# A change to a kernel

A Trainium2 kernel in raw Bass. Each change is traced through the code before it is run; then its result is given, and at the end why.

## The inputs

From the reference program:

~~~python
D_MODEL = 2048
BATCH = 1
SEQ = 256
DEPTH = 1
RMS_EPS = 1e-6
ATTN_HEADS = 16
ATTN_HEAD_DIM = 128
Q_LORA = 512
KV_LORA = 256
IDX_HEADS = 16
IDX_DIM = 64
INDEX_TOPK = 256
Q_BLOCK = 128
SSM_EXPAND = 2
SSM_INNER = SSM_EXPAND * D_MODEL
SSM_HEAD_DIM = 64
SSM_HEADS = SSM_INNER // SSM_HEAD_DIM
SSM_GROUPS = 8
SSM_HEADS_PER_GROUP = SSM_HEADS // SSM_GROUPS
SSM_STATE = 128
SSM_CONV = 4
SSM_CONV_DIM = SSM_INNER + 2 * SSM_GROUPS * SSM_STATE
SSM_CHUNK = 256
PEER_HEADS = 8
PEER_NKEYS = 128
PEER_EXPERTS = PEER_NKEYS * PEER_NKEYS
PEER_KEY_DIM = 128
PEER_TOPK = 16
PEER_BLOCK = 128
IN_WIDTHS = (Q_LORA, KV_LORA, IDX_DIM, IDX_HEADS, SSM_INNER, SSM_CONV_DIM, SSM_HEADS, D_MODEL, D_MODEL)
IN_WIDTH = sum(IN_WIDTHS)
IN_OFFSETS = tuple(int(o) for o in np.cumsum(IN_WIDTHS)[:-1])
kernel_name = "hybrid_dsa_mamba2_peer_block"
_drawn_inputs = setup_inputs
def setup_inputs(seed: int = 0) -> dict:
    key = jax.random.key(seed)
    ks = jax.random.split(key, 26)
    L = DEPTH
    f32 = jnp.float32
    def nrm(k, shape, fan_in):
        return jax.random.normal(k, shape, f32) * (fan_in ** -0.5)
    def gain(k, n):
        return 1.0 + 0.02 * jax.random.normal(k, (L, n), f32)
    dt0 = jnp.exp(jax.random.uniform(ks[13], (L, SSM_HEADS), f32, minval=float(np.log(1e-3)), maxval=float(np.log(1e-1))))
    return {
        "x": jax.random.normal(ks[0], (BATCH, SEQ, D_MODEL), f32),
        "g_norm1": gain(ks[1], D_MODEL),
        "w_in": nrm(ks[2], (L, D_MODEL, IN_WIDTH), D_MODEL),
        "g_cq": gain(ks[3], Q_LORA),
        "g_ckv": gain(ks[4], KV_LORA),
        "w_uq": nrm(ks[5], (L, Q_LORA, ATTN_HEADS * ATTN_HEAD_DIM), Q_LORA),
        "w_ukv": nrm(ks[6], (L, KV_LORA, ATTN_HEADS * 2 * ATTN_HEAD_DIM), KV_LORA),
        "g_qn": gain(ks[7], ATTN_HEAD_DIM),
        "g_kn": gain(ks[8], ATTN_HEAD_DIM),
        "w_iq": nrm(ks[9], (L, Q_LORA, IDX_HEADS * IDX_DIM), Q_LORA),
        "w_o_attn": nrm(ks[10], (L, ATTN_HEADS * ATTN_HEAD_DIM, D_MODEL), ATTN_HEADS * ATTN_HEAD_DIM),
        "conv_w": nrm(ks[11], (L, SSM_CONV, SSM_CONV_DIM), SSM_CONV),
        "conv_b": 0.02 * jax.random.normal(ks[12], (L, SSM_CONV_DIM), f32),
        "dt_bias": dt0 + jnp.log(-jnp.expm1(-dt0)),
        "a_log": jnp.log(jax.random.uniform(ks[14], (L, SSM_HEADS), f32, minval=1.0, maxval=16.0)),
        "d_skip": 1.0 + 0.1 * jax.random.normal(ks[15], (L, SSM_HEADS), f32),
        "g_ssm": gain(ks[16], SSM_INNER),
        "w_o_ssm": nrm(ks[17], (L, SSM_INNER, D_MODEL), SSM_INNER),
        "w_out": nrm(ks[18], (L, D_MODEL, D_MODEL), D_MODEL),
        "g_norm2": gain(ks[19], D_MODEL),
        "w_peer_q": nrm(ks[20], (L, D_MODEL, PEER_HEADS * 2 * PEER_KEY_DIM), D_MODEL),
        "peer_keys": nrm(ks[21], (L, PEER_HEADS, 2, PEER_NKEYS, PEER_KEY_DIM), PEER_KEY_DIM),
        "peer_u": nrm(ks[22], (L, PEER_EXPERTS, D_MODEL), D_MODEL),
        "peer_v": nrm(ks[23], (L, PEER_EXPERTS, D_MODEL), PEER_HEADS),
    }
def setup_inputs(seed=0):
    import zlib
    import numpy as np
    out = dict(_drawn_inputs(seed))
    spreads = {}
    factors = {'g_cq': 3.142,
     'g_ckv': 5.605,
     'g_qn': 6.281,
     'g_kn': 7.519,
     'g_ssm': 16.726,
     'conv_b': 3.958,
     'g_norm2': 7.468}
    for name, (base, spread) in spreads.items():
        noise = np.random.default_rng([zlib.crc32(name.encode()), seed]).standard_normal(out[name].shape)
        drawn = base * np.exp(spread * noise) if base else spread * noise
        out[name] = __import__('jax').numpy.asarray(drawn.astype(out[name].dtype))
    for name, factor in factors.items():
        out[name] = (out[name] * factor).astype(out[name].dtype)
    return out
~~~

## The kernel

This version passes the check below. Parts that the changes do not touch are left out, as marked.

~~~python
from contextlib import ExitStack
import concourse.bass as bass
from concourse import mybir
ALU = mybir.AluOpType
ACT = mybir.ActivationFunctionType
AX = mybir.AxisListType
F32 = mybir.dt.float32
F32R = mybir.dt.float32r
I32 = mybir.dt.int32
U32 = mybir.dt.uint32
P = 128
BANK = 512
# ... lines 13 to 20 stand in the diff
EPS = 1e-6
RSQRT_MAGIC = float(0x5F3759DF)
class Steps:
    def __init__(self, eng, sem):
        self.eng, self.sem, self.n, self.offset = eng, sem, 0, 0
# ... lines 26 to 31 left out
    def wait_apart(self, passed):
        self.wait()
        self.eng.sem_inc(passed, 1)
    def enter(self, index, per_trip, first=0):
        self.n -= first * per_trip
        self.start, self.per = self.n, per_trip
        self.offset, self.first = index * per_trip, first
    def leave(self, trips):
        assert self.n - self.start == self.per, (self.n - self.start, self.per)
        self.n, self.offset = self.start + self.per * (trips + self.first), 0
def hybrid_block(nc, x, g_norm1, w_in, g_cq, g_ckv, w_uq, w_ukv, g_qn, g_kn, w_iq, w_o_attn,
                 conv_w, conv_b, dt_bias, a_log, d_skip, g_ssm, w_o_ssm, w_out,
                 g_norm2, w_peer_q, peer_keys, peer_u, peer_v, out):
    T, D = x.shape[1], x.shape[2]
    NT = T // P
    KC = D // P
# ... lines 48 to 51 left out
    IDXD = w_iq.shape[2] // IDXH
    TOPK = T // 4
    SH = dt_bias.shape[1]
    INNER = g_ssm.shape[1]
    SG = 8
    GH = SH // SG
    SHD = INNER // SH
# ... lines 59 to 62 left out
    PH = peer_keys.shape[1]
    NK = peer_keys.shape[3]
    PK = 16
# ... lines 66 to 75 left out
    KP = KC // PIECE_KC
# ... lines 77 to 91 left out
    top = [(nc.sbuf_base + 63) // 64 * 64]
    most = [0]
    def sb(name, shape, dtype=F32):
        size = 4
        for s in shape[1:]:
            size *= s
        t = nc.alloc_sbuf_tensor_at(name, shape, dtype, offset=top[0])
        top[0] += (size + 31) // 32 * 32
        most[0] = max(most[0], top[0])
        return t
    ident = sb("ident", [P, P])
# ... lines 103 to 127 left out
    r_bc = top[0]
    bc_t = sb("bc_t", [P, 2 * SG, T])
    r_after_bc = top[0]
# ... lines 131 to 155 left out
    top[0] = r_qi
# ... lines 157 to 159 left out
    top[0] = r_attn_end
# ... lines 161 to 163 left out
    top[0] = r_after_bc
# ... lines 165 to 169 left out
    top[0] = r_attn_end
    ckvn = sb("ckvn", [P, NT, KVL])
    kidx2 = sb("kidx2", [P, NT, 2, IDXD])
    sp = sb("sp", [P, 8, NT * SH])
    x_junk2 = sb("x_junk2", [P, D])
    qi_lo = sb("qi_lo", [P, IDXH * IDXD // P, T], F32R)
    top[0] = r_after_bc
# ... lines 177 to 179 left out
    r_after_y = top[0]
# ... lines 181 to 187 left out
    x_tok = sb("x_tok", [P, NT, BANK])
    top[0] -= 2 * 4 * 4 * T
    y_skip = sb("y_skip", [P, NT, BANK])
    top[0] += 4 * NT * BANK
# ... lines 192 to 197 stand in the diff
    keys = sb("keys", [P, 2 * PH, P])
    top[0] = r_keys
    h2 = sb("h2", [P, NT, D])
    keys_t = sb("keys_t", [P, 2 * PH, NK])
    r_late = top[0]
    top[0] = r_bc
    gain2 = sb("gain2", [P, D])
    sq2 = sb("sq2", [P, NT, BANK])
    top[0] -= 4 * NT * BANK
    qp = sb("qp", [P, 2, 4, T])
# ... lines 208 to 241 stand in the diff
        acc = [ctx.enter_context(nc.psum_tensor(f"acc{i}", [P, 2, BANK], F32)) for i in "AB"]
        A, B = acc
        small = ctx.enter_context(nc.psum_tensor("small", [P, 2, BANK], F32))
        pair_d = ctx.enter_context(nc.psum_tensor("pair_d", [P, 2, BANK], F32))
# ... lines 246 to 251 left out
        small_full = sem("small_full")
        small_free_act = sem("small_free_act")
        small_free_dve = sem("small_free_dve")
# ... lines 255 to 262 left out
        pool_passed = sem("pool_passed")
# ... lines 264 to 293 left out
        yb_ready = sem("yb_ready")
        gated_a = sem("gated_a")
        mixed = sem("mixed")
        rstd2_ready = sem("rstd2_ready")
# ... lines 298 to 312 stand in the diff
        U_first = 9
        U_idx = U_first + 4
        U_cum = U_idx + IDXH
        U_attn = U_cum + 1
# ... lines 317 to 320 left out
        G_U, G_ACT, G_DVE = 12, 10, 2
        sf_act_g, sf_dve_g = sf_act_j + J * J_ACT, sf_dve_j + J * J_DVE
        U_late = U_ssm + SG * G_U
        sf_act_l, sf_dve_l = sf_act_g + SG * G_ACT, sf_dve_g + SG * G_DVE
# ... lines 325 to 330 left out
        af_dve_l, af_act_l = af_dve_g + 5 * SG, af_act_g + 2 * SG
        N_CONSTS = 7
        CQ_AT = (4, 5)
        FIRST_TOP = KP
# ... lines 335 to 343 stand in the diff
                    + sum(m % RING == k % RING and m <= k for m in gates))
        class At:
            def __init__(self, k, index=0, per=0):
                self.k, self.index, self.per = k, index, per
            def plus(self, n):
                return At(self.k + n, self.index, self.per)
            def count(self, add=0):
                return self.index * self.per + (self.k + add) if self.per else self.k + add
            def landed(self):
                loads, per = self.k // RING + 1, self.per // RING
                loads += min(max(self.k // RING + 1 - KP // RING, 0), KP // RING)
                if self.per == G_P:
                    trip, k = divmod(self.k - n_ssm, G_P)
                    loads += gate_loads(trip, k)
                    per += gate_loads(1, 0)
                elif self.k >= n_wout:
                    loads += gate_loads(SG, 0)
                return self.index * (per * 16) + loads * 16 if self.per else loads * 16
# ... lines 362 to 364 left out
        def done(eng, at):
            eng.wait_ge(w_used, at.count(1))
        block = ctx.enter_context(nc.Block())
        @block.sync
        def _(sp):
            for t in range(NT):
                sp.dma_start(x_sb[:, t, :], x[0, t * P:(t + 1) * P, :]).then_inc(x_landed[t], 16)
            def piece(n, local, w, row0, col0, width=BANK):
                slot = local % RING
                if not (isinstance(n, int) and n < RING):
                    sp.wait_ge(lo_split, n - RING + 1)
                src = w[0, bass.ds(row0, PIECE_KC * P), bass.ds(col0, width)]
                sp.dma_start(w_raw[:, slot, :, 0:width],
                             src.rearrange("(k p) n -> p k n", p=P)).then_inc(raw_landed[slot], 16)
# ... lines 379 to 381 left out
            def gate_block(n, local, g):
                for j in range(KP):
                    slot = (local + j) % RING
                    sp.wait_ge(lo_split, n + j - RING + 1)
                    half = BANK // 2
                    for b in range(2):
                        src = w_in[0, j * PIECE_KC * P:(j + 1) * PIECE_KC * P,
                                   bass.ds(g * half + (c_gate + b * D), half)]
                        sp.dma_start(w_raw[:, slot, :, b * half:(b + 1) * half],
                                     src.rearrange("(k p) n -> p k n", p=P)).then_inc(raw_landed[slot], 16)
            full_block(n_first, 0, w_in, c_cq, QL)
            for j in range(KP):
                n = n_first + KP + j
                piece(n, n, w_in, j * PIECE_KC * P, c_ckv, IN2 - SH)
                src = w_in[0, j * PIECE_KC * P:(j + 1) * PIECE_KC * P, c_dt:c_dt + SH]
                sp.dma_start(w_raw[:, n % RING, :, IN2 - SH:IN2],
                             src.rearrange("(k p) n -> p k n", p=P)).then_inc(raw_landed[n % RING], 16)
            for i, v in enumerate((dt_bias, a_log, d_skip)):
                sp.dma_start(steps_bc[:, i, :], v[0:1, :].broadcast_to([P, SH])).then_inc(steps_landed, 16)
# ... lines 401 to 413 left out
            with sp.Fori(0, SG) as g:
# ... lines 415 to 419 left out
                    for k in range(2):
                        piece(n + 3 * KP + 2 * d + k, 2 * d + k, w_o_ssm, g * BANK + k * PIECE_KC * P, d * BANK)
            for base, w in ((n_wout, w_out), (n_pq, w_peer_q)):
# ... lines 423 to 430 stand in the diff
        def _(pool):
            steps = Steps(pool, pool_step)
            def select(t, pattern, base, channel, fill):
# ... lines 434 to 436 left out
            steps.mark(pool.memset(ident[:, :], 0.0))
# ... lines 438 to 454 left out
            pool.tensor_copy(ident_r[:, :], ident[:, :]).then_inc(consts, 1)
# ... lines 456 to 461 left out
            pool.wait_ge(small_free_dve, 1)
            with pool.Fori(0, J) as j:
                pool.wait_ge(acc_free_dve, j * J_AD + af_dve_j)
                pool.tensor_copy(conv_g[:, :, :], taps[:, :, bass.ds(j * 4 + XC, 4)]).then_inc(conv_g_ready, 1)
            pool.wait_ge(steps_landed, 48)
            pool.wait_ge(da_lo, 1)
            pool.wait_ge(small_free_dve, sf_dve_j)
# ... lines 469 to 474 left out
            with pool.Fori(0, SG) as g:
                pool.wait_ge(small_free_dve, g * G_DVE + sf_dve_g)
                pool.tensor_copy(conv_g[:, :, :], taps[:, :, bass.ds(g * 4, 4)]).then_inc(group_ready, 1)
                pool.tensor_copy(bc_g[:, :, :], bc_pairs[:, :, bass.ds(g, 1), :].rearrange("p k g t -> p k (g t)")).then_inc(group_ready, 1)
                pool.tensor_copy(per_head_g[:, :, :], per_head[:, :, bass.ds(g * GH, GH)]).then_inc(group_ready, 1)
                pool.tensor_copy(da_g[:, :, :], da_split[:, :, bass.ds(g * GH, GH)].bitcast(F32)).then_inc(group_ready, 1)
                pool.tensor_copy(gain_g[:, :], columns[:, bass.ds(g * 4 + (5 * CC + KC), 4)]).then_inc(group_ready, 1)
                pool.wait_ge(group_ready, g * 5 + 5)
                pool.wait_ge(small_free_act, g * G_ACT + (sf_act_g + G_ACT))
# ... lines 484 to 492 left out
            for d in range(4):
                cols = slice(d * BANK, (d + 1) * BANK)
                pool.wait_ge(acc_free_dve, af_dve_l - 4 + d + 1)
                steps.mark(pool.tensor_tensor(yb[:, :, cols], yb[:, :, cols], gate_b[:, :, cols], ALU.mult))
                steps.wait()
                pool.tensor_tensor(ya[:, :, cols], ya[:, :, cols], yb[:, :, cols], ALU.add).then_inc(mixed, 1)
            pool.wait_ge(small_free_dve, sf_dve_l)
            pool.wait_ge(acc_free_dve, af_dve_l)
            for t in range(NT):
# ... lines 502 to 532 stand in the diff
                slot = at.k % RING
                act.wait_ge(raw_landed[slot], at.landed())
                if at.per or at.k >= RING:
                    act.wait_ge(w_used, at.count(1 - RING))
                w = width_of(at)
                act.activation(w_hi[:, slot, :, 0:w], w_raw[:, slot, :, 0:w], ACT.Copy).then_inc(hi_split, 1)
            def tick(at):
                if at.per or at.k + AHEAD < n_all:
                    split(at.plus(AHEAD))
            def full(u):
                act.wait_ge(small_full, u + 1)
# ... lines 544 to 564 left out
            act.activation(x_junk2[:, :], x_sb[:, 1, :], ACT.Square, accum_out=ss[:, 1:2]).then_inc(x_squared, 1)
            act.wait_ge(x_rstd, 1)
            act.activation(x_sb[:, 1, :], x_sb[:, 1, :], ACT.Copy, scale=rstd[:, 1:2]).then_inc(xn_ready, 1)
            def x1_turn(r):
                if r % 2 == 0:
                    d = r // 2
                    act.wait_ge(acc_free_dve, af_dve_l + d + 1)
                    for t in range(NT):
                        act.activation(sq2[:, t, :], x1[:, t, d * BANK:(d + 1) * BANK], ACT.Square,
                                       accum_out=ss[:, 8 + 4 * t + d:9 + 4 * t + d]).then_inc(x1_squared, 1)
# ... lines 575 to 583 left out
            for n in range(2 * KP + 4):
# ... lines 585 to 587 left out
                if n == KP - 1:
                    done(act, At(n))
                    for t in range(NT):
                        act.activation(sq_flat[:, t * BANK:t * BANK + QL], A[:, t, 0:QL], ACT.Square,
                                       accum_out=ss[:, t:t + 1]).then_inc(squared, 1)
# ... lines 593 to 595 left out
                if n == 2 * KP - 1:
                    done(act, At(n))
                    act.wait_ge(acc_free_dve, 1)
                    for t in range(NT):
                        act.activation(sq_flat[:, t * BANK:t * BANK + KVL], B[:, t, 0:KVL], ACT.Square,
                                       accum_out=ss[:, t:t + 1]).then_inc(squared, 1)
# ... lines 602 to 626 left out
            with act.Fori(0, J) as j:
# ... lines 628 to 636 left out
                for k in range(2):
                    tick(at(2 + k))
                    done(act, at(2 + k))
                    ps = (A if k == 0 else B)[:, :, :].rearrange("p t (h n) -> p t h n", h=2)
# ... lines 641 to 654 left out
                for h in range(4):
# ... lines 656 to 658 left out
                    for t, (a, b) in enumerate(((0, P), (P, 3 * P))):
                        act.activation(prob[:, h, a:b], prob[:, h, a:b], ACT.Exp, bias=row_max[:, h, t:t + 1],
                                       accum_out=row_sum[:, h, t:t + 1]).then_inc(exped, 1)
# ... lines 662 to 686 left out
            with act.Fori(0, SG) as g:
# ... lines 688 to 699 left out
                for k in range(4):
                    tick(at(KP + k))
                    for i in (2 * k, 2 * k + 1):
                        full(use(i))
                        act.activation(mix_t[:, i, 0:2 * P], small[:, i % 2, 0:2 * P], ACT.Exp,
                                       bias=per_head_g[:, 0, i:i + 1])
                        act.activation(mix_t[:, i, 2 * P:3 * P], small[:, i % 2, 2 * P:3 * P], ACT.Exp,
                                       bias=per_head_g[:, 1, i:i + 1]).then_inc(small_free_act, 1)
# ... lines 708 to 712 left out
                for t in range(NT):
                    full(use(8 + t))
                    act.activation(x_tok[:, t, :], small[:, t, :], ACT.Copy).then_inc(small_free_act, 1)
# ... lines 716 to 718 left out
                act.activation(z_act[:, :, :], A[:, :, :], ACT.Silu).then_inc(acc_free_act, 1)
                tick(at(2 * KP))
                for t in range(NT):
                    act.wait_ge(y_gated, g * NT + (t + 1))
                    act.activation(y_skip[:, t, :], z_act[:, t, :], ACT.Square,
                                   accum_out=ss[:, t:t + 1]).then_inc(y_squared, 1)
# ... lines 725 to 731 left out
                half = BANK // 2
# ... lines 733 to 737 left out
            for r in range(2):
                turn_hi(U_late + r, r % 2, act_hi, None, 2 * r)
            for n in range(4 * KP):
                b, k = n // KP, n % KP
                tick(At(n_wout + n))
                if n + 2 < KP:
                    turn_hi(U_late + n + 2, n % 2, act_hi, None, 2 * (n + 2))
                if b == 1 and k < 2:
                    for r in (2 * k, 2 * k + 1):
                        full(U_late + 8 + r)
                        act.activation(keys_t[:, 4 * r:4 * r + 4, :].rearrange("p c k -> p (c k)"),
# ... lines 749 to 762 stand in the diff
                    act.activation(sc[t][:, 4 * b:4 * b + 4, :].rearrange("p c k -> p (c k)"),
                                   small[:, t, :], ACT.Copy, scale=rstd[:, t:t + 1]).then_inc(small_free_act, 1)
            for n in range(4 * KP):
                b, k = n // KP, n % KP
                tick(At(n_pq + n))
                if n < 2:
                    x1_turn(6 + n)
                if b and k == SCORES_AT:
# ... lines 771 to 802 stand in the diff
            def split(at):
                slot = at.k % RING
                dve.wait_ge(hi_split, at.count(1))
                w = width_of(at)
                dve.tensor_tensor(w_lo[:, slot, :, 0:w], w_raw[:, slot, :, 0:w], w_hi[:, slot, :, 0:w].bitcast(F32),
                                  ALU.subtract).then_inc(lo_split, 1)
            def tick(at):
                if at.per or at.k + AHEAD < n_all:
                    split(at.plus(AHEAD))
            def step(instruction):
                steps.mark(instruction)
                steps.wait()
# ... lines 815 to 840 left out
            def turn_lo(count, bank, hi, lo, gain, first):
                dve.wait_ge(turned_hi, count)
# ... lines 843 to 963 left out
            with dve.Fori(0, J) as j:
# ... lines 965 to 1016 left out
                for r in range(2):
                    dve.wait_ge(turned_hi, j * 2 + (T_j + r + 1))
                    heads = bass.ds(j * 4 + 2 * r, 2)
# ... lines 1020 to 1027 left out
            with dve.Fori(0, SG) as g:
# ... lines 1029 to 1069 left out
                for d in range(4):
# ... lines 1071 to 1073 left out
                    ps = (A, B, A, pair_d)[d]
                    dve.tensor_tensor(yb[:, :, d * BANK:(d + 1) * BANK], yb[:, :, d * BANK:(d + 1) * BANK],
                                      ps[:, :, :], ALU.add).then_inc(acc_free_dve, 1)
# ... lines 1077 to 1083 left out
            for n in range(4 * KP):
# ... lines 1085 to 1090 left out
                if k == KP - 1:
                    done(dve, At(n_wout + n))
                    if b == 0:
                        dve.wait_ge(late_landed[0], 16 * NT)
# ... lines 1095 to 1101 stand in the diff
                def best16(vals, idxs, tables):
                    for k in range(2):
                        e = slice(8 * k, 8 * k + 8)
                        for v, tb in zip(vals, tables):
                            steps.mark(dve.max(v[:, e], tb))
                        wait()
                        for v, ix, tb in zip(vals, idxs, tables):
                            steps.mark(dve.max_index(ix[:, e], v[:, e], tb))
# ... lines 1110 to 1132 stand in the diff
                step(dve.tensor_copy(pair_f[:, :, :], pair_hl[:, :, :]))
                picks = (pick, cand)
                for c in range(2):
                    steps.mark(dve.tensor_tensor(picks[c][:, :, :], pair_f[:, c, :].unsqueeze(2).broadcast_to([P, PK, PK]),
                                                 iota16[:, :].unsqueeze(1).broadcast_to([P, PK, PK]), ALU.is_equal))
                steps.wait()
                for c in range(2):
                    steps.mark(dve.tensor_tensor(picks[c][:, :, :], picks[c][:, :, :],
                                                 top_f[:, c, :].unsqueeze(1).broadcast_to([P, PK, PK]), ALU.mult))
                steps.wait()
# ... lines 1143 to 1185 stand in the diff
                    ticked[0] += 1
            ticked = [0]
            for n in range(FIRST_TOP + 1):
                next_tick()
                if n < 2:
                    x1_turn(6 + n)
                if n == 2:
                    dve.wait_ge(x1_squared, 4 * NT)
                    step(dve.tensor_reduce(ss[:, 0:NT], ss[:, 8:16].rearrange("p (t d) -> p t d", d=4), AX.X, ALU.add))
                    rsqrt(NT, D)
                    dve.sem_inc(rstd2_ready, 1)
                    dve.wait_ge(late_landed[2], 16)
                    dve.wait_ge(small_free_act, sf_act_l + 4)
                    dve.wait_ge(acc_free_dve, af_dve_l + 4)
                if 3 <= n < 3 + NT:
# ... lines 1201 to 1217 stand in the diff
                slot = at.k % RING
                pe.wait_ge(lo_split, at.count(1))
                for i in range(PIECE_KC):
                    start, stop = first and i == 0, last and i == PIECE_KC - 1
                    if channels:
                        for c in range(4):
                            o = chan(acc_out, c)
                            wh = w_hi[:, slot, i, c * P:(c + 1) * P]
                            wl = w_lo[:, slot, i, c * P:(c + 1) * P]
# ... lines 1227 to 1244 left out
            def turn(bank, src, first):
# ... lines 1246 to 1249 left out
                ins.then_inc(small_full, 1)
# ... lines 1251 to 1255 left out
            transpose_to(small[:, 0, 4 * CC:COLS], rows[0:n_vec, 2, :], n_vec).then_inc(small_full, 1)
# ... lines 1257 to 1287 left out
            for h in range(IDXH):
                half = slice(IDXD * (h % 2), IDXD * (h % 2) + IDXD)
# ... lines 1290 to 1387 left out
            with pe.Fori(0, SG) as g:
# ... lines 1389 to 1424 left out
                for i in range(GH):
                    cols = slice(i * SHD, (i + 1) * SHD)
# ... lines 1427 to 1463 left out
            for n in range(4 * KP):
                b, k = n // KP, n % KP
                if b == 0:
                    pe.wait_ge(small_free_dve, sf_dve_l + k + 1)
# ... lines 1468 to 1477 left out
                if b and k in X1_AT:
                    if n == KP + X1_AT[0]:
                        pe.wait_ge(small_free_act, sf_act_l + 4)
                    turn_x1(2 * (b - 1) + X1_AT.index(k))
            def key_scores(b):
                pe.wait_ge(acc_free_act, af_act_l + b + 1)
                for t in range(NT):
                    if b:
                        pe.wait_ge(small_free_act, sf_act_l + 4 + NT * (b - 1) + t + 1)
# ... lines 1487 to 1489 left out
                    ins.then_inc(small_full, 1)
            for n in range(4 * KP):
                b, k = n // KP, n % KP
                if n == 0:
                    pe.wait_ge(acc_free_dve, af_dve_l + 3)
                    pe.wait_ge(small_free_dve, sf_dve_l + 8 + 6)
                if n in (6, 7):
                    pe.wait_ge(small_free_dve, sf_dve_l + 8 + n + 1)
# ... lines 1498 to 1501 left out
                piece(At(n_pq + n), BANK, (A, B)[b % 2], q_act_hi, q_act_lo, PIECE_KC * k, k == 0, k == KP - 1, True)
                if n < 2:
                    turn_x1(6 + n)
# ... lines 1505 to 1510 stand in the diff
_OUTS = [((1, 256, 2048), "float32")]
def kernel(**inputs):
    import numpy as _np
# ... lines 1514 to 1529 left out
~~~

## The check

Each version is built for the chip and then run in the instruction-level simulator with its race detector on. The run must end, and the outputs must be finite and agree with the reference within bounds. A version can fail by a data race, a semaphore race, a deadlock, NaN or inf, wrong values, a read of memory that it has not written, or a refusal by the build. The simulator fills memory that was never written with NaN and refuses most reads of bytes that still belong to an earlier tile.

## Change 1, to the kernel above

~~~diff
--- before.py
+++ after.py
@@ -13,8 +13,9 @@
 PIECE_KC = 2
 RING = 4
 AHEAD = RING - 1
-GATHERS = 8
-EARLY = 4
+U_RING = 4
+V_RING = 8
+GROUP = 32
 NEG = -1.0e30
 FAR = 3.0e38
 TAKEN = -3.4e38
@@ -192,6 +193,7 @@
     z_act = sb("z_act", [P, NT, BANK])
     yt_hi = sb("yt_hi", [P, 4, T], F32R)
     yt_lo = sb("yt_lo", [P, 4, T], F32R)
+    UNITS = NT * PH
     top[0] = r_after_y
     x1 = sb("x1", [P, NT, D])
     r_keys = top[0]
@@ -208,34 +210,35 @@
     top[0] = r_after_bc
     q_act_hi = sb("q_act_hi", [P, KC, T], F32R)
     q_act_lo = sb("q_act_lo", [P, KC, T], F32R)
-    sc_first = sb("sc_first", [P, 2 * (PH + 1), NK])
-    sc_u = sb("sc_u", [P, 2, NK])
+    sc_first = sb("sc_first", [P, 2 * PH, NK])
     top_v = sb("top_v", [P, 2, PK])
     top_i = sb("top_i", [P, 2, PK], U32)
     top_f = sb("top_f", [P, 2, PK])
     cand = sb("cand", [P, PK, PK])
-    pair_v = sb("pair_v", [P, PK])
     pair_i = sb("pair_i", [P, PK], U32)
     pair_hl = sb("pair_hl", [P, 2, PK], U32)
     pair_f = sb("pair_f", [P, 2, PK])
     pick = sb("pick", [P, PK, PK])
     part = sb("part", [P, 2, PK])
-    eid = sb("eid", [P, NT, PK], U32)
-    g_exp = sb("g_exp", [P, PK])
-    g_max = sb("g_max", [P, 1])
-    g_sum = sb("g_sum", [P, NT])
+    pair_v = sb("pair_v", [P, UNITS, PK])
+    g_max = sb("g_max", [P, UNITS])
+    g_sum = sb("g_sum", [P, UNITS])
     g_inv = sb("g_inv", [P, 1])
-    gate = sb("gate", [P, NT, PK])
-    dots = sb("dots", [P, NT, PK])
-    gelu = sb("gelu", [P, NT, PK])
-    share = sb("share", [P, NT, PK])
+    eid = sb("eid", [P, UNITS, PK], U32)
+    gate = sb("gate", [P, UNITS, PK])
+    dots = sb("dots", [P, UNITS, PK])
+    gelu = sb("gelu", [P, UNITS, PK])
     assert top[0] <= r_after_y
     top[0] = r_late
-    sc = [sc_first, sb("sc_last", [P, 2 * (PH + 1), NK])]
+    sc = [sc_first, sb("sc_last", [P, 2 * PH, NK])]
+    v_eid = sb("v_eid", [P, UNITS, PK // 4, 4], U32)
+    weight = sb("weight", [P, 2, PK // 4, 4, GROUP])
+    share = sb("share", [P, UNITS, PK])
     top[0] = r_act
-    slots = sb("slots", [P, GATHERS, D])
-    assert EARLY * D * 4 <= 2 * KC * T * 4
-    assert top[0] <= r_bc and most[0] <= nc.sbuf_usable_end, most[0]
+    u_slots = sb("u_slots", [P, U_RING, D])
+    v_slots = sb("v_slots", [P, V_RING, D])
+    assert U_RING * D * 4 <= 2 * KC * T * 4
+    assert top[0] <= r_after_bc and most[0] <= nc.sbuf_usable_end, most[0]
     with ExitStack() as ctx:
         def sem(name):
             return ctx.enter_context(nc.semaphore(name))
@@ -298,15 +301,18 @@
         late_landed = [sem(f"late_landed{i}") for i in range(3)]
         x1_squared = sem("x1_squared")
         h2_ready = sem("h2_ready")
-        sc_padded = sem("sc_padded")
-        unit_sc = sem("unit_sc")
         unit_ids = sem("unit_ids")
         top_ready = sem("top_ready")
         gate_exp = sem("gate_exp")
-        gathered = [sem(f"gathered{i}") for i in range(GATHERS)]
-        slot_free = sem("slot_free")
+        u_landed = [sem(f"u_landed{i}") for i in range(U_RING)]
+        v_landed = [sem(f"v_landed{i}") for i in range(V_RING)]
+        u_free = sem("u_free")
+        v_free = sem("v_free")
+        v_ids = sem("v_ids")
         shared = sem("shared")
         gelued = sem("gelued")
+        weighed = sem("weighed")
+        merged = sem("merged")
         stored = sem("stored")
         U_turn_x = 1
         S0_dve = 1 + 8
@@ -335,9 +341,7 @@
         TOP_TICKS = 3
         X1_AT = (4, 5)
         SCORES_AT = 0
-        UNIT_ROWS = 2 * PK
-        def slot_of(i, early):
-            return i % EARLY if early else (i + EARLY) % GATHERS
+        LEAD = 2
         def gate_loads(trips, k):
             gates = range(2 * KP, 3 * KP)
             return (trips * sum(m % RING == k % RING for m in gates)
@@ -423,8 +427,8 @@
                 with sp.Fori(0, 2) as d:
                     for k in range(2):
                         full_block(d * (2 * KP) + (base + k * KP), k * KP, w, d * (2 * BANK) + k * BANK)
-            sp.wait_ge(slot_free, PH * NT * UNIT_ROWS)
             for t in range(NT):
+                sp.wait_ge(merged, 2 * (t + 1))
                 sp.dma_start(out[0, t * P:(t + 1) * P, :], x1[:, t, :]).then_inc(stored, 16)
             sp.wait_ge(stored, 16 * NT)
         @block.gpsimd
@@ -502,31 +506,38 @@
                 pool.dma_start(x1[:, t, :], x[0, t * P:(t + 1) * P, :]).then_inc(late_landed[0], 16)
             pool.dma_start(keys[:, :, :], peer_keys[0].rearrange("h c k d -> k (h c) d")).then_inc(late_landed[1], 16)
             pool.dma_start(gain2[:, :], g_norm2[0:1, :].broadcast_to([P, D])).then_inc(late_landed[2], 16)
-            pool.wait_ge(small_free_dve, sf_dve_l + 8)
-            for t in range(NT):
-                pool.memset(sc[t][:, 2 * PH:2 * PH + 2, :], 0.0).then_inc(sc_padded, 1)
-            def gather(h, t, early):
-                pool.wait_ge(unit_ids, h * NT + (t + 1))
-                for half, table in enumerate((peer_u[0], peer_v[0])):
-                    for k in range(PK):
-                        i = (2 * t + half) * PK + k
-                        if not early:
-                            pool.wait_ge(slot_free, h * UNIT_ROWS * NT + (i - GATHERS + 1))
-                            pool.sem_inc(pool_passed, 1)
-                        elif i >= EARLY:
-                            pool.wait_ge(slot_free, i - EARLY + 1)
-                            pool.sem_inc(pool_passed, 1)
-                        slot = slot_of(i, early)
-                        pool.indirect_dma_start(slots[:, slot, :], None, table,
-                                                bass.IndirectOffsetOnAxis(ap=eid[:, t, k:k + 1], axis=0)
-                                                ).then_inc(gathered[slot], 16)
+            def gather_u(u, k):
+                n = PK * u + k
+                if n >= U_RING:
+                    pool.wait_ge(u_free, n - U_RING + 1)
+                    pool.sem_inc(pool_passed, 1)
+                pool.indirect_dma_start(u_slots[:, n % U_RING, :], None, peer_u[0],
+                                        bass.IndirectOffsetOnAxis(ap=eid[:, u, k:k + 1], axis=0)
+                                        ).then_inc(u_landed[n % U_RING], 16)
+            def gather_v(u, m):
+                n = PK * u + m
+                if n >= V_RING:
+                    pool.wait_ge(v_free, (n - V_RING) // 4 + 1)
+                    pool.sem_inc(pool_passed, 1)
+                pool.indirect_dma_start(v_slots[:, n % V_RING, :], None, peer_v[0],
+                                        bass.IndirectOffsetOnAxis(ap=v_eid[:, u, m // 4, m % 4:m % 4 + 1], axis=0)
+                                        ).then_inc(v_landed[n % V_RING], 16)
             pool.wait_ge(w_used, n_pq)
-            for t in range(NT):
-                gather(0, t, True)
+            for u in range(LEAD):
+                pool.wait_ge(unit_ids, u + 1)
+                for k in range(PK):
+                    gather_u(u, k)
             pool.wait_ge(w_used, n_all)
-            with pool.Fori(1, PH) as h:
-                for t in range(NT):
-                    gather(h, t, False)
+            pool.wait_ge(h2_ready, NT)
+            pool.wait_ge(small_full, U_late + 20 + 4 * NT)
+            for u in range(UNITS):
+                if u + LEAD < UNITS:
+                    pool.wait_ge(unit_ids, u + LEAD + 1)
+                pool.wait_ge(v_ids, u + 1)
+                for k in range(PK):
+                    if u + LEAD < UNITS:
+                        gather_u(u + LEAD, k)
+                    gather_v(u, k)
         @block.scalar
         def _(act):
             def split(at):
@@ -749,14 +760,17 @@
                                        small[:, r % 2, :], ACT.Copy).then_inc(small_free_act, 1)
                 if b and k in X1_AT:
                     x1_turn(2 * (b - 1) + X1_AT.index(k))
-            def unit_scores(count, src):
-                if not isinstance(count, int) or count:
-                    act.wait_ge(unit_ids, count)
-                act.activation(sc_u[:, :, :], src, ACT.Copy).then_inc(unit_sc, 1)
-            def unit_softmax(count, t):
-                act.wait_ge(top_ready, count)
-                act.activation(gate[:, t, :], pair_v[:, :], ACT.Exp, bias=g_max[:, 0:1],
-                               accum_out=g_sum[:, t:t + 1]).then_inc(gate_exp, 1)
+            def unit_softmax(u):
+                act.wait_ge(top_ready, u + 1)
+                act.activation(gate[:, u, :], pair_v[:, u, :], ACT.Exp, bias=g_max[:, u:u + 1],
+                               accum_out=g_sum[:, u:u + 1]).then_inc(gate_exp, 1)
+            def spread_ids(u):
+                act.wait_ge(unit_ids, u + 1)
+                for g in range(4):
+                    for i in range(4):
+                        ins = act.activation(v_eid[i * GROUP:(i + 1) * GROUP, u, :, g],
+                                             eid[g * GROUP:(g + 1) * GROUP, u, 4 * i:4 * i + 4], ACT.Copy)
+                ins.then_inc(v_ids, 1)
             def query_scores(b):
                 for t in range(NT):
                     full(U_late + 20 + NT * b + t)
@@ -771,32 +785,23 @@
                     if b == 1:
                         act.wait_ge(rstd2_ready, 1)
                     query_scores(b - 1)
-                    if b == 1:
-                        act.wait_ge(small_free_act, sf_act_l + 4 + NT)
-                        unit_scores(0, sc[0][:, 0:2, :])
                 if n == FIRST_TOP + TOP_TICKS:
-                    unit_softmax(1, 0)
-                    unit_scores(1, sc[1][:, 0:2, :])
+                    unit_softmax(0)
                 if k == KP - 1:
                     done(act, At(n_pq + n))
                     act.activation(qp[:, b % 2].rearrange("p c t -> p (c t)"),
                                    (A if b % 2 == 0 else B)[:, :, :].rearrange("p b n -> p (b n)"),
                                    ACT.Copy).then_inc(acc_free_act, 1)
             query_scores(3)
-            act.wait_ge(small_free_act, sf_act_l + 4 + 4 * NT)
-            act.wait_ge(sc_padded, NT)
-            def unit(h, t):
-                heads = slice(2 * t, 2 * t + 2) if isinstance(h, int) else bass.ds(h * 2 + 2 * t, 2)
-                if not isinstance(h, int) or t:
-                    unit_scores(h * NT + (t + 1), sc[1 - t][:, heads, :])
-                act.wait_ge(slot_free, h * (NT * UNIT_ROWS) + (t * UNIT_ROWS + PK))
-                act.activation(gelu[:, t, :], dots[:, t, :], ACT.Gelu).then_inc(gelued, 1)
-                unit_softmax(h * NT + (t + 2), 1 - t)
-            for t in range(NT):
-                unit(0, t)
-            with act.Fori(1, PH) as h:
-                for t in range(NT):
-                    unit(h, t)
+            spread_ids(0)
+            unit_softmax(1)
+            spread_ids(1)
+            for u in range(UNITS):
+                if u + LEAD < UNITS:
+                    unit_softmax(u + LEAD)
+                    spread_ids(u + LEAD)
+                act.wait_ge(u_free, PK * (u + 1))
+                act.activation(gelu[:, u, :], dots[:, u, :], ACT.Gelu).then_inc(gelued, 1)
         @block.vector
         def _(dve):
             steps = Steps(dve, dve_step)
@@ -1095,7 +1100,8 @@
                     cols = slice(b * BANK, (b + 1) * BANK)
                     dve.tensor_tensor(x1[:, :, cols], x1[:, :, cols], (A, B)[b % 2][:, :, :],
                                       ALU.add).then_inc(acc_free_dve, 1)
-            def top_experts(count, t, between=None):
+            def top_experts(u, between):
+                t, h = u // PH, u % PH
                 def wait():
                     steps.wait_apart(dve_passed)
                 flat = cand[:, :, :].rearrange("p i j -> p (i j)")
@@ -1110,23 +1116,19 @@
                             if k == 0:
                                 steps.mark(dve.match_replace(tb, v[:, e], tb, TAKEN))
                         wait()
-                dve.wait_ge(unit_sc, count)
-                if not isinstance(count, int) or count > 1:
-                    dve.wait_ge(gate_exp, count - 1)
+                dve.wait_ge(small_free_act, sf_act_l + 4 + NT * (h // 2) + t + 1)
                 steps.mark(dve.tensor_copy(part[:, 0, :], iota16[:, :]))
                 wait()
                 best16([top_v[:, c, :] for c in range(2)], [top_i[:, c, :] for c in range(2)],
-                       [sc_u[:, c, :] for c in range(2)])
-                if between:
-                    between()
+                       [sc[t][:, 2 * h + c, :] for c in range(2)])
+                between()
                 steps.mark(dve.tensor_copy(top_f[:, :, :], top_i[:, :, :]))
                 steps.mark(dve.tensor_tensor(cand[:, :, :], top_v[:, 0, :].unsqueeze(2).broadcast_to([P, PK, PK]),
                                              top_v[:, 1, :].unsqueeze(1).broadcast_to([P, PK, PK]), ALU.add))
                 wait()
-                best16([pair_v], [pair_i], [flat])
-                dve.tensor_scalar(g_max[:, 0:1], pair_v[:, 0:1], -1.0, None, ALU.mult).then_inc(top_ready, 1)
-                if between:
-                    between()
+                best16([pair_v[:, u, :]], [pair_i], [flat])
+                dve.tensor_scalar(g_max[:, u:u + 1], pair_v[:, u, 0:1], -1.0, None, ALU.mult).then_inc(top_ready, 1)
+                between()
                 steps.mark(dve.tensor_scalar(pair_hl[:, 0, :], pair_i[:, :], 4, None, ALU.logical_shift_right))
                 steps.mark(dve.tensor_scalar(pair_hl[:, 1, :], pair_i[:, :], PK - 1, None, ALU.bitwise_and))
                 steps.wait()
@@ -1143,43 +1145,38 @@
                 for c in range(2):
                     steps.mark(dve.tensor_reduce(part[:, c, :], picks[c][:, :, :], AX.X, ALU.add))
                 steps.wait()
-                dve.scalar_tensor_tensor(eid[:, t, :], part[:, 0, :], float(NK), part[:, 1, :], ALU.mult,
+                dve.scalar_tensor_tensor(eid[:, u, :], part[:, 0, :], float(NK), part[:, 1, :], ALU.mult,
                                          ALU.add).then_inc(unit_ids, 1)
-            TOP_STEPS = 1 + (2 + 4 + 2 + 2) + 2 + (1 + 2 + 1 + 1) + 2 + 1 + 2 + 2 + 2
-            def unit(h, t, early, between=None):
-                def landed(i):
-                    slot = slot_of(i, early)
-                    if early:
-                        dve.wait_ge(gathered[slot], (i // EARLY + 1) * 16)
-                    else:
-                        per = NT * UNIT_ROWS // GATHERS * 16
-                        first = NT * UNIT_ROWS // EARLY * 16 if slot < EARLY else 0
-                        dve.wait_ge(gathered[slot], h * per + (first - per + (i // GATHERS + 1) * 16))
-                    return slots[:, slot, :]
-                dotted = [0]
-                def some_dots():
-                    for k in range(dotted[0], dotted[0] + PK // 4):
-                        slot = landed(t * UNIT_ROWS + k)
-                        dve.tensor_tensor_reduce(slot, slot, h2[:, t, :], 1.0, 0.0, ALU.mult, ALU.add,
-                                                 dots[:, t, k:k + 1]).then_inc(slot_free, 1)
-                        if between:
-                            between(k)
-                    dotted[0] += PK // 4
-                some_dots()
-                top_experts(h * NT + (t + 2), 1 - t, some_dots)
-                some_dots()
-                dve.wait_ge(gate_exp, h * NT + (t + 1))
-                step(dve.reciprocal(g_inv[:, 0:1], g_sum[:, t:t + 1]))
-                dve.wait_ge(gelued, h * NT + (t + 1))
-                dve.scalar_tensor_tensor(share[:, t, :], gelu[:, t, :], g_inv[:, 0:1], gate[:, t, :], ALU.mult,
+            def some_dots(u, first, n):
+                for k in range(first, first + n):
+                    i = PK * u + k
+                    dve.wait_ge(u_landed[i % U_RING], (i // U_RING + 1) * 16)
+                    slot = u_slots[:, i % U_RING, :]
+                    dve.tensor_tensor_reduce(slot, slot, h2[:, u // PH, :], 1.0, 0.0, ALU.mult, ALU.add,
+                                             dots[:, u, k:k + 1]).then_inc(u_free, 1)
+            def weights_of(u):
+                dve.wait_ge(gate_exp, u + 1)
+                step(dve.reciprocal(g_inv[:, 0:1], g_sum[:, u:u + 1]))
+                dve.wait_ge(gelued, u + 1)
+                dve.scalar_tensor_tensor(share[:, u, :], gelu[:, u, :], g_inv[:, 0:1], gate[:, u, :], ALU.mult,
                                          ALU.mult).then_inc(shared, 1)
-                dve.wait_ge(shared, h * NT + (t + 1))
-                for k in range(PK):
-                    i = t * UNIT_ROWS + PK + k
-                    slot = landed(i)
-                    dve.wait_ge(slot_free, h * (NT * UNIT_ROWS) + i)
-                    dve.scalar_tensor_tensor(x1[:, t, :], slot, share[:, t, k:k + 1],
-                                             x1[:, t, :], ALU.mult, ALU.add).then_inc(slot_free, 1)
+                dve.wait_ge(shared, u + 1)
+                if u >= 2:
+                    dve.wait_ge(v_free, 4 * (u - 1))
+                for g in range(4):
+                    tokens = slice(g * GROUP, (g + 1) * GROUP)
+                    for i in range(4):
+                        ins = dve.tensor_tensor(
+                            weight[i * GROUP:(i + 1) * GROUP, u % 2, :, g, :],
+                            ident[tokens, tokens].unsqueeze(1).broadcast_to([GROUP, 4, GROUP]),
+                            share[tokens, u, 4 * i:4 * i + 4].unsqueeze(2).broadcast_to([GROUP, 4, GROUP]), ALU.mult)
+                ins.then_inc(weighed, 1)
+            def merge(t):
+                dve.wait_ge(v_free, 4 * PH * (t + 1))
+                for i, ps in enumerate(((A, B), (small, pair_d))[t]):
+                    cols = x1[:, t, i * 2 * BANK:(i + 1) * 2 * BANK]
+                    dve.tensor_tensor(cols, cols, ps[:, :, :].rearrange("p b n -> p (b n)"),
+                                      ALU.add).then_inc(merged, 1)
             def next_tick():
                 if ticked[0] < 4 * KP:
                     tick(At(n_pq + ticked[0]))
@@ -1201,17 +1198,39 @@
                     t = n - 3
                     dve.scalar_tensor_tensor(h2[:, t, :], x1[:, t, :], rstd[:, t:t + 1], gain2[:, :],
                                              ALU.mult, ALU.mult).then_inc(h2_ready, 1)
-            top_experts(1, 0, next_tick)
+            top_experts(0, next_tick)
             next_tick()
             dve.wait_ge(h2_ready, NT)
-            for t in range(NT):
-                unit(0, t, True, (lambda k: (next_tick(), next_tick() if k % 4 == 3 else None)) if t == 0 else None)
-            assert ticked[0] == 4 * KP
-            with dve.Fori(1, PH) as h:
-                steps.enter(h, NT * (TOP_STEPS + 1), 1)
-                for t in range(NT):
-                    unit(h, t, False)
-                steps.leave(PH - 1)
+            def ticked_dots(u, first, n):
+                for k in range(first, first + n):
+                    some_dots(u, k, 1)
+                    next_tick()
+            ticked_dots(0, 0, 4)
+            dotted = [4]
+            def two_dots():
+                ticked_dots(0, dotted[0], 2)
+                dotted[0] += 2
+            top_experts(1, two_dots)
+            ticked_dots(0, 8, 8)
+            while ticked[0] < 4 * KP:
+                next_tick()
+            for u in range(1, UNITS):
+                some_dots(u, 0, 4)
+                weights_of(u - 1)
+                dotted = [4]
+                def four_dots():
+                    some_dots(u, dotted[0], 4)
+                    dotted[0] += 4
+                if u + 1 < UNITS:
+                    top_experts(u + 1, four_dots)
+                else:
+                    four_dots()
+                    four_dots()
+                some_dots(u, 12, 4)
+                if u == PH + LEAD:
+                    merge(0)
+            weights_of(UNITS - 1)
+            merge(1)
         @block.tensor
         def _(pe):
             def piece(at, width, acc_out, hi, lo, kc, first, last, channels):
@@ -1505,6 +1524,21 @@
                 if k == SCORES_AT and b:
                     key_scores(b - 1)
             key_scores(3)
+            pe.wait_ge(small_free_act, sf_act_l + 4 + 4 * NT)
+            for u in range(UNITS):
+                t, h = u // PH, u % PH
+                pe.wait_ge(weighed, u + 1)
+                for q in range(4):
+                    n = PK * u + 4 * q
+                    for g in range(4):
+                        pe.wait_ge(v_landed[(n + g) % V_RING], ((n + g) // V_RING + 1) * 16)
+                    for c in range(4):
+                        ps = ((A, B), (small, pair_d))[t][c // 2]
+                        for g in range(4):
+                            ins = pe.matmul(ps[g * GROUP:(g + 1) * GROUP, c % 2, :], weight[:, u % 2, q, g, :],
+                                            v_slots[:, (n + g) % V_RING, c * BANK:(c + 1) * BANK],
+                                            start=h == 0 and q == 0, stop=h == PH - 1 and q == 3)
+                    ins.then_inc(v_free, 1)
 _INS = ["x", "g_norm1", "w_in", "g_cq", "g_ckv", "w_uq", "w_ukv", "g_qn", "g_kn", "w_iq", "w_o_attn",
         "conv_w", "conv_b", "dt_bias", "a_log", "d_skip", "g_ssm", "w_o_ssm", "w_out",
         "g_norm2", "w_peer_q", "peer_keys", "peer_u", "peer_v"]
~~~

### Trace

1. Hunks in order.
 - Constants: `GATHERS`/`EARLY` become `U_RING = 4`, `V_RING = 8`, `GROUP = 32`.
 - Layout: `UNITS = 16`. `pair_v`, `g_max`, `g_sum`, `eid`, `gate`, `dots`, `gelu` become per unit, `sc` loses its pad, and `sc_u` goes. `v_eid`, `weight`, `share` sit after `sc_last`. `u_slots`/`v_slots` start at `r_act` and may reach `r_after_bc`.
 - Semaphores: `u_landed`, `v_landed`, `u_free`, `v_free`, `v_ids`, `weighed`, `merged` replace `gathered`, `slot_free`, `sc_padded`, `unit_sc`. `LEAD = 2`.
 - Sync: each store of `x1` waits on `merged`.
 - Pool: separate U and V gathers, fully unrolled.
 - ACT: `unit_softmax(u)`, `spread_ids(u)`, then the Gelu.
 - DVE: `top_experts`, `some_dots`, `weights_of`, `merge`.
 - PE: V rows weighted by matmuls into A, B, `small`, `pair_d`.

2. Space after `r_after_bc`. `q_act_hi` and `q_act_lo` take 32768 and `sc_first` 8192, giving 40960. Three `top_*` add 384, `cand` 1024, `pair_i` 64, `pair_hl`/`pair_f` 256, `pick` 1024, `part` 128, giving 43840. `pair_v` adds 1024, `g_max` and `g_sum` 128, `g_inv` 32, and four unit arrays 4096, giving 49120 bytes. The lines that set `r_after_y` are left out, so the assert cannot be evaluated. The late region gains v_eid 1024, weight 4096 and share 1024, less 1024 from the pad. Its limit is not printed.

3. Slots over older buffers. `u_slots` is 32768 bytes, equal to `2 * KC * T * 4`, and waits `w_used, n_pq`. `v_slots` is 65536 bytes more. Could it overwrite live `w_*`, `gain2` or `qp`? Pool waits `w_used, n_all`, then `h2_ready, NT` for `gain2`, then `small_full, U_late + 20 + 4 * NT` = U_late+28. The last key score is use U_late+20+6+1 = U_late+27, whose completion makes the count U_late+28. The `qp` reads are therefore over before the first V gather.

4. Index mapping. `v_eid[32i+s, u, q, g]` takes `eid[32g+s, u, 4i+q]`. `weight[32i+s, u%2, q, g, s']` is `ident[s,s'] * share[32g+s, u, 4i+q]`. The V gather m has q = m//4, g = m%4, and PE reads slot (16u+4q+g)%8. The matmul over 128 partitions sums four experts i for token 32g+s'. Over q = 0..3 all 16 experts are covered. The ids are below 16384, so the fp32 copy through ACT is exact.

5. Operand legality. In the weight `tensor_tensor`, both SBUF inputs start at 32g, so they share a quadrant and the Trainium skill's Vector hazard for inputs in different quadrants does not arise. The matmul output is 32 partitions at 0, 32, 64 or 96, by 512 fp32 columns: one bank.

6. Accumulation flags. `start=h == 0 and q == 0` opens each (bank, g) once per t. The Trainium skill's PSUM page says a starting matmul clears its bank on the 32-partition quadrants it writes. Groups g = 0..3 lie in different quadrants and c picks different banks, so no start erases another group.

7. Bank handover. PE waits `small_free_act, sf_act_l + 4 + 4 * NT` before the V matmuls, covering the last ACT read of `small`. `key_scores(3)` waited for `af_act_l + 4`, covering ACT's copies out of A and B. `merge(0)` waits `v_free` 32, when PE has moved to `small` and `pair_d`.

8. Early U gathers. n = 0..3 go without a wait; n = 4 waits `u_free` 1, n = 31 waits 28. DVE does unit 0's sixteen dots: 4 before `top_experts(1)`, 4 inside it and 8 after. `u_free` reaches 16. Unit 1's first four dots use n = 16..19, whose gathers wait for at most 16. DVE thus reaches `weights_of(0)` with `u_free` = 20.

9. ACT's order at that time. Inside the query loop it runs `unit_softmax(0)`, needing `top_ready` 1 and raising `gate_exp` to 1. After `query_scores(3)` come `spread_ids(0)`, `unit_softmax(1)` (`top_ready` 2) and `spread_ids(1)` (`unit_ids` 2). DVE meets all of these with `top_experts(0)` and `top_experts(1)`, neither of which needs Gelu.

10. ACT's first loop trip, u = 0. `if u + LEAD < UNITS` gives 2 < 16, so `unit_softmax(2)` comes first: `act.wait_ge(top_ready, u + 1)` with argument 2 needs `top_ready` ≥ 3. Only after that, and after `spread_ids(2)` (`unit_ids` ≥ 3), does ACT issue the Gelu whose increment takes `gelued` to 1.

11. Does DVE supply `top_ready` = 3 by then? Calls so far are `top_experts(0)` and `top_experts(1)`, one increment each, so the value is 2. The third call is in `for u in range(1, UNITS)` at u = 1. The order there is `some_dots(1, 0, 4)`, `weights_of(0)`, then `top_experts(2, four_dots)`. `weights_of(0)` holds `dve.wait_ge(gate_exp, 1)`, which passes, and `dve.wait_ge(gelued, 1)`.

12. Can anything else raise `gelued`? Its only increment is on the ACT Gelu in the loop, behind the wait of step 10. ACT executes its stream in order, as does DVE. ACT waits for `top_ready` 3 and sits at 2; DVE waits for `gelued` 1 and sits at 0. The cycle is closed whatever the DMA timing.

13. Was the lead perhaps meant to match? The removed ACT `unit` issued Gelu before `unit_softmax(h * NT + (t + 2), 1 - t)`, and the removed DVE `unit` ran `top_experts` before waiting on `gelued`. Both orders are now reversed. The lead is 2 on ACT, but DVE has completed only units 0 and 1 when it asks for Gelu of unit 0.

14. The others follow. Pool can issue up to n = 23 (`u_free` 20), and n = 24 waits for 21. PE waits for `weighed` 1. Sync waits for `merged` 2. None of them can release ACT or DVE.

15. Weighing: the data layout, flags and overlays traced above give no fault, and the unseen space limits are the only thing that could fail earlier. The ACT/DVE cycle at `top_ready` 3 against `gelued` 1 is certain on every schedule. The forecast is a hang at the first unit's Gelu, before any output is stored.

Verdict before the run: it deadlocks (chance of passing: 2 in 100).

### Result

The version deadlocked.

~~~text
DeadlockException: Deadlock detected!
simulate(): machine quiescent with 29 timeline(s) still parked — deadlock:
  core 0 I-1037: parked on SemWait { wait: SyncWait { sync_type: semaphore, id: 182, ant_name: Some("merged"), wait_mode: sem_ge_imm, wait_value: Some(2), wait_reg: None }, receive_overhead_ns: 0 }
  core 0 I-11509: parked on SemWait { wait: SyncWait { sync_type: semaphore, id: 181, ant_name: Some("weighed"), wait_mode: sem_ge_imm, wait_value: Some(1), wait_reg: None }, receive_overhead_ns: 12 }
  core 0 I-1315: parked on SemWait { wait: SyncWait { sync_type: semaphore, id: 176, ant_name: Some("u_free"), wait_mode: sem_ge_imm, wait_value: Some(21), wait_reg: None }, receive_overhead_ns: 8 }
  core 0 I-4836: parked on SemWait { wait: SyncWait { sync_type: semaphore, id: 162, ant_name: Some("top_ready"), wait_mode: sem_ge_imm, wait_value: Some(3), wait_reg: None }, receive_overhead_ns: 8 }
[cut]
~~~

## Trying a fix

Steps 10 to 12 already found this fault. The message parks I-4836 on `top_ready` 3, the ACT wait of `unit_softmax(2)`, ahead of the Gelu that `gelued` 1 needs; `weighed` 1, `merged` 2 and `u_free` 21 only follow. The message is cut. A repair issues each Gelu first.

~~~diff
--- before.py
+++ after.py
@@ -798,9 +798,9 @@
             spread_ids(1)
             for u in range(UNITS):
+                act.wait_ge(u_free, PK * (u + 1))
+                act.activation(gelu[:, u, :], dots[:, u, :], ACT.Gelu).then_inc(gelued, 1)
                 if u + LEAD < UNITS:
                     unit_softmax(u + LEAD)
                     spread_ids(u + LEAD)
-                act.wait_ge(u_free, PK * (u + 1))
-                act.activation(gelu[:, u, :], dots[:, u, :], ACT.Gelu).then_inc(gelued, 1)
         @block.vector
         def _(dve):
~~~

Gelu of unit u now needs only `u_free` 16(u + 1), which the DVE reaches before `weights_of(u)`; the softmax and ids of unit u + 2 then follow `top_experts(u + 2)`. Pool's U gathers of unit u + 2 wait for at most 16u + 44, twelve dots into that unit, so no second cycle appears. No buffer moves. The remaining risk is what the hang hid: the V matmuls, the merges, the overlays on left-out lines and the values. Chance of passing: 77 in 100.

The patched version passed the check.

The pass confirms that the reordered loop ends without a race and within bounds; it was not run on a chip. The patch cures the cycle. Every unit keeps its work. Moving `weights_of(u - 1)` behind `top_experts(u + 1, four_dots)` would also break the cycle, but it was not run. The forecast's "needs only `u_free` 16(u + 1)" names only the Gelu's own wait. Up to unit 14 the Gelu of unit u also stands behind `unit_softmax(u + 1)` and `spread_ids(u + 1)`, which for unit 0 come before the loop. DVE runs `top_experts(u + 1)` before `weights_of(u)`, so these waits close no cycle.

## Why change 1 failed

The rule is the code's: an instruction behind an unmet wait in its engine's stream cannot satisfy the other engine's wait. Before the change, ACT's `unit` issued the Gelu ahead of `unit_softmax`, and DVE's `unit` ran `top_experts` for the next unit ahead of its wait for that Gelu. The change keeps that order on DVE, but on ACT it puts the softmax of unit u + 2 ahead of the Gelu of unit u. The hang guide of the Trainium skill lists an unsatisfiable set of waits among the usual causes of a hang, so a chip would hang too (not run).

The trace in hindsight. The forecast was right, and steps 10 to 12 decided it. Step 14 also holds: it foretold where Pool, PE and Sync would stop. Step 13 is wrong that both orders were reversed: on DVE, before and after the change, `top_experts` for unit u + 1 comes ahead of the wait for Gelu of unit u, and that for unit u + 2 comes behind it. Only ACT's order was reversed. Step 2 left the space limits open because their lines are omitted; the failing run reached simulation, so the build did not refuse this version for space. The failing run did not test the matmul flags and the mapping of ids to weights in steps 4 and 6, since PE never got past its first wait for `weighed`; the patched version, which leaves those lines alone, passed.

To carry over. When a software pipeline is given a longer lead, check the order of waits and signals on every engine in it: for the first trip and for a general one, count the producer's calls issued before its own wait on the consumer, and compare that with the value the consumer needs before it signals back. The leads need not be equal, as long as that value is reached.
